# A change to a kernel

A Trainium2 kernel in raw Bass. Each change is traced through the code before it is run; then its result is given, and at the end why.

## The inputs

From the reference program:

~~~python
D_MODEL = 1024
BATCH = 1
SEQ = 512
DEPTH = 1
HEAD_DIM = 64
A_HEADS = D_MODEL // 128
B_HEADS = D_MODEL // 256
C_HEADS = D_MODEL // 256
A_DIM = A_HEADS * HEAD_DIM
B_DIM = B_HEADS * HEAD_DIM
C_DIM = C_HEADS * HEAD_DIM
D_MIX = A_DIM + B_DIM + C_DIM
IN_SPLITS = (A_DIM, A_DIM, A_DIM, A_HEADS, 2 * B_DIM, B_DIM, B_HEADS, B_HEADS, B_DIM, C_DIM, C_DIM, C_DIM, C_DIM)
IN_WIDTH = 3 * A_DIM + A_HEADS + 4 * B_DIM + 2 * B_HEADS + 4 * C_DIM
Q_BLOCK = 128
MLSTM_CHUNK = 64
HGRN_CHUNK = 16
MLSTM_CONV = 4
FFN_CONV = 3
D_FF = ((8 * D_MODEL // 3 + 255) // 256) * 256
EPS = 1e-6
ROPE_THETA = 10000.0
NORM_EPS = 1e-6
DIFF_HEADS = 4
DIFF_HEAD_DIM = 64
DIFF_V_DIM = 2 * DIFF_HEAD_DIM
DIFF_WIDTH = DIFF_HEADS * DIFF_V_DIM
DIFF_QK_COLS = DIFF_HEADS * 2 * DIFF_HEAD_DIM
MLA_HEADS = 4
MLA_NOPE = 128
MLA_ROPE = 64
MLA_V = 128
MLA_Q_RANK = 384
MLA_KV_RANK = 256
MLA_WIDTH = MLA_HEADS * MLA_V
IN_COLS = sum(SPLIT_SIZES)
_drawn_inputs = setup_inputs
def setup_inputs(seed=0):
    out = dict(first_inputs(seed))
    for name, value in second_inputs(seed + 1).items():
        if name != "x":
            out[name + "_2"] = value
    return out
def setup_inputs(seed=0):
    import zlib
    import numpy as np
    out = dict(_drawn_inputs(seed))
    spreads = {}
    factors = {'a_q_g': 5.184,
     'a_k_g': 5.099,
     'out_g': 4.174,
     'norm_ffn_g': 4.647,
     'ffn_conv_b': 4.396,
     'norm_in_2': 3.403,
     'diff_lambda_q1_2': 43.584,
     'diff_lambda_q2_2': 8.0,
     'diff_lambda_k2_2': 8.0,
     'diff_subln_2': 22.538,
     'mla_q_norm_2': 8.0,
     'mla_kv_norm_2': 8.0,
     'diff_lambda_k1_2': 8.0}
    for name, (base, spread) in spreads.items():
        noise = np.random.default_rng([zlib.crc32(name.encode()), seed]).standard_normal(out[name].shape)
        drawn = base * np.exp(spread * noise) if base else spread * noise
        out[name] = __import__('jax').numpy.asarray(drawn.astype(out[name].dtype))
    for name, factor in factors.items():
        out[name] = (out[name] * factor).astype(out[name].dtype)
    return out
~~~

## The kernel

This version passes the check below. Parts that the changes do not touch are left out, as marked.

~~~python
from contextlib import ExitStack
import numpy as np
import concourse.bass as bass
from concourse import mybir
F32 = mybir.dt.float32
F32R = mybir.dt.float32r
BF16 = mybir.dt.bfloat16
I32 = mybir.dt.int32
ACT = mybir.ActivationFunctionType
ALU = mybir.AluOpType
AX = mybir.AxisListType
P = 128
T = 512
NB = T // P
D = 1024
KD = D // P
HD = 64
AH, BH, CH = 8, 4, 4
# ... lines 19 to 22 left out
FHALF = (12, FT - 12)
# ... lines 24 to 30 left out
OFF_AQ, OFF_AK, OFF_AV, OFF_AF, OFF_BQK, OFF_BV, OFF_BI, OFF_BF, OFF_BO, OFF_CQ, OFF_CF, OFF_CI, OFF_CG, _ = (
# ... lines 32 to 35 left out
for _name, _n in [("g_ffn", 8), ("g_in2", 8), ("g_out", 8), ("b_aq", 4), ("b_ak", 4), ("b_bqk", 4),
                  ("b_bo", 2), ("b_cq", 2), ("b_cf", 2), ("b_cg", 2), ("g_cq2", 3), ("g_ckv", 2), ("lb", 2),
                  ("w_bconv", 16), ("g_sub", 1), ("g_aq", 1), ("g_ak", 1), ("b_gate", 1), ("w_fconv", 132),
                  ("b_fconv", 44)]:
# ... lines 40 to 42 left out
for _name, _n in [("ident", 128), ("ones", 128), ("blk", 128), ("neg", 128), ("tri", 128), ("chunk", 128),
                  ("rep", 128), ("win", 96), ("inchunk", 8), ("sel", 8), ("eps", 1), ("freq", 1), ("sign", 1), ("halfpi", 1)]:
# ... lines 45 to 50 left out
        at, n = CCOL[name]
# ... lines 52 to 69 left out
def two_blocks(nc, x_d, w_in_d, b_in_d, w_gate_d, w_out_d, w_up_d, w_down_d, pos_d, w_in2_d, lam_d, w_uq_d, w_ukv_d,
               w_pd_d, w_pm_d, w_out2_d, g_mix_d, g_fin_d, par_d, con_d, out_d):
    ctx = ExitStack()
    with ctx:
        base = 1152
        def sb(name, shape, dt, kib):
            return nc.alloc_sbuf_tensor_at(name, shape, dt, offset=base + int(round(kib * KIB)))
        def sem(name):
            return ctx.enter_context(nc.semaphore(name))
# ... lines 79 to 81 left out
        act_step, dve_step = (sem(n) for n in ("act_step", "dve_step"))
# ... lines 83 to 87 left out
        hg_a, hg_a_used, hg_q, hg_att_s, hg_kdT_mm, hg_kdT_s = (
            sem(n) for n in ("hg_a", "hg_a_used", "hg_q", "hg_att_s", "hg_kdT_mm", "hg_kdT_s"))
        hg_vx, hg_u_mm, hg_u_s, hg_scan, hg_rep_mm, hg_dm, hg_o_mm, hg_n, hg_done = (
            sem(n) for n in ("hg_vx", "hg_u_mm", "hg_u_s", "hg_scan", "hg_rep_mm", "hg_dm", "hg_o_mm", "hg_n", "hg_done"))
        nrm_sq, nrm_mm, nrm_rs, nrm_done, qk_done = (sem(n) for n in ("nrm_sq", "nrm_mm", "nrm_rs", "nrm_done", "qk_done"))
# ... lines 93 to 97 left out
        ya_var, ya_rs, ya_n, ya_hi, ys_hi, y_lo = (sem(n) for n in ("ya_var", "ya_rs", "ya_n", "ya_hi", "ys_hi", "y_lo"))
        n_sq, n_mm, n_rs, col_mm, n_hi, n_lo = (sem(n) for n in ("n_sq", "n_mm", "n_rs", "col_mm", "n_hi", "n_lo"))
        gate_on, gd_z, gm_z, gd_on, gm_on = (sem(n) for n in ("gate_on", "gd_z", "gm_z", "gd_on", "gm_on"))
        zp_zero, conv_g, conv_u, silu_ready, hidden, hid_hi, hid_lo = (
            sem(n) for n in ("zp_zero", "conv_g", "conv_u", "silu_ready", "hidden", "hid_hi", "hid_lo"))
        rot_ready, sin_ready, cos_ready, lam_s, lam_e, lam_done, rope_z, rope_done = (
            sem(n) for n in ("rot_ready", "sin_ready", "cos_ready", "lam_s", "lam_e", "lam_done", "rope_z", "rope_done"))
        dif_s_mm, dif_m, dif_e, dif_c, dif_t_mm, dif_pt, dif_v_mm, dif_o_free = (
# ... lines 106 to 113 stand in the diff
            sem(n) for n in ("ssf_ready", "xo_g", "f_var", "f_rs", "out_act", "out_dve", "out_done"))
        raw_in = [sem(f"raw_in{i}") for i in range(2)]
        tile_done = sem("tile_done")
        ring_free = [sem(f"ring_free{i}") for i in range(2)]
# ... lines 118 to 128 left out
        M = 104
# ... lines 130 to 188 left out
        sdg = sb("sdg", [P, 4, T], F32, M + 50)
# ... lines 190 to 193 left out
        kr = sb("kr", [P, T], F32, M + 96)
# ... lines 195 to 199 left out
        on2 = sb("on2", [P, 4, P], F32, M + 22)
        sq2 = sb("sq2", [P, 4, P], F32, M + 24)
# ... lines 202 to 210 stand in the diff
        latL = [sb(f"latL{i}", [P, T], F32R, M + (82, 84, 86, 88, 116)[i]) for i in range(5)]
        mH = sb("mH", [P, KD, T], F32R, M + 26)
        mL = sb("mL", [P, KD, T], F32R, M + 42)
# ... lines 214 to 222 left out
        bank = [ctx.enter_context(nc.psum_tensor(f"bank{i}", [P, T], F32)) for i in range(6)]
# ... lines 224 to 230 left out
        def sm(n):
            at = sm_at[0]
            sm_at[0] += n
            assert sm_at[0] <= 300
            return small[:, at:at + n]
# ... lines 236 to 239 left out
        gq8 = sm(1)
        colB = sm(32)
        denB, recB = sm(4), sm(4)
        msB, rsB = sm(16), sm(16)
# ... lines 244 to 250 stand in the diff
        nlam = sm(1)
        gsub = sm(1)
        ssf = sm(16)
        sst, rsf = sm(4), sm(4)
# ... lines 255 to 257 left out
        def chunk(name, *areas):
            parts, at = [], 0
            for sources in areas:
                if not isinstance(sources, list):
                    sources = [sources]
                nk, n = sources[0].shape[1], sum(src.shape[2] for src in sources)
# ... lines 264 to 271 left out
        def tile(name, of=None):
            tile_at[name] = len(tiles)
            tiles.append(name)
            if of is not None:
                last_use[chunk_of[of]] = len(tiles) - 1
# ... lines 277 to 287 left out
        def stage(*s):
            order.append(s)
# ... lines 290 to 307 left out
        for kind, at in (("a_q", OFF_AQ), ("a_k", OFF_AK), ("a_v", OFF_AV)):
# ... lines 309 to 311 left out
        def in_tile(kind, i, of):
            tile((kind, i), of)
            stage(kind, i)
# ... lines 315 to 333 left out
        in_tile("c_g", 0, "c_g")
        attend(2)
        stage("gate_math")
        in_tile("c_g", 1, "c_g")
# ... lines 338 to 413 stand in the diff
            tile(("wo_a", j), f"wo_a{j // 4}")
# ... lines 415 to 430 left out
        def down_half(half):
            k0, nk = half * FHALF[0], FHALF[half]
# ... lines 433 to 450 left out
        for kind, at in (("dq", OFF_DQ), ("dk", OFF_DK), ("dv", OFF_DV)):
# ... lines 452 to 459 left out
        for c in range(2):
            in2_chunk(f"dg{c}", [(OFF_DG + 256 * c, 256)])
# ... lines 462 to 508 stand in the diff
            chunk(f"pj{c}", k_pd[:, :, 256 * c:256 * c + 256], k_pm[:, :, 256 * c:256 * c + 256])
            for kind, of in (("gd", f"gd{c}"), ("gm", f"gm{c}"), ("pd", f"pj{c}"), ("pm", f"pj{c}")):
                for i in (2 * c, 2 * c + 1):
                    tile((kind, i), of)
# ... lines 513 to 520 left out
        def upto(name):
            return tile_at[name] + 1
        def bank_free(name):
            return ring_free[tile_at[name] % 2]
        def drains(name):
            return tile_at[name] // 2 + 1
        def at_ring(name):
            return ring[tile_at[name] % 2]
        def v3(ap, b):
            return ap.rearrange("p (a b) -> p a b", b=b)
# ... lines 531 to 537 left out
        def _(sp):
# ... lines 539 to 545 left out
            for c, (name, parts, n) in enumerate(chunks):
# ... lines 547 to 557 left out
                if c == 0:
                    for i, (at, w) in enumerate(((OFF_AV, 512), (OFF_BV, 256), (OFF_CI, 256))):
                        to = (0, 512, 768)[i]
# ... lines 561 to 583 left out
        def _(pe):
# ... lines 585 to 589 left out
            def product(out, pairs, last=True, before=None):
                for n, ((ah, al), (bh, bl)) in enumerate(pairs):
                    if before is not None:
                        before(n)
                    pe.matmul(out, ah, bh, start=(n == 0), stop=False)
                    pe.matmul(out, ah, bl, start=False, stop=False)
                    mm = pe.matmul(out, al, bh, start=False, stop=(last and n == len(pairs) - 1))
                return mm
# ... lines 598 to 602 left out
            def channels(name, of, col, acts, nk=KD, part=0, before=None, turn=0):
                out = open_bank(name)
                wh, wl = weights(of, part)
# ... lines 606 to 609 left out
            def tokens(name, of, i, acts):
                out = open_bank(name)
                wh, wl = weights(of)
# ... lines 613 to 619 left out
            for s in order:
# ... lines 621 to 647 left out
                elif kind == "hg_att":
# ... lines 649 to 651 left out
                    first = 0 if n == 0 else j
# ... lines 653 to 663 left out
                elif kind == "hg_rep":
                    p, hh = s[1:]
# ... lines 666 to 671 left out
                    pe.matmul(bank[2 + hh][:], cc("rep", slice(32 * hh, 32 * hh + LC)), attS[32 * hh:32 * hh + LC, p, :],
                              start=True, stop=True).then_inc(hg_rep_mm, 1)
                elif kind == "hg_u":
# ... lines 675 to 680 stand in the diff
                    for hh in range(2):
                        mm = pe.matmul(bank[4 + n % 2][64 * hh:64 * hh + 64, :], kdT[:, p, b, 64 * hh:64 * hh + 64],
                                       Vx[2 * (n % 2) + hh][:], start=True, stop=True)
# ... lines 684 to 789 left out
                elif kind == "wo_b":
# ... lines 791 to 795 left out
                    wh, wl = weights(f"wo_b{j // 4}")
                    col = P * (j % 4)
                    product(out[:], [((wh[:, k, col:col + P], wl[:, k, col:col + P]), (hH[:, 4 + k, :], hL[:, 4 + k, :])) for k in range(4)],
                            last=False)
# ... lines 800 to 820 left out
                elif kind in ("gate", "up"):
                    def first(k):
                        pe.wait_ge(n_lo, k + 1)
                    channels(s, f"{kind}{s[1] // 2}", P * (s[1] % 2), act, before=first if s == ("gate", 0) else None, turn=KD // 2)
# ... lines 825 to 835 stand in the diff
                    channels(s, f"{kind}{s[1] // 2}", P * (s[1] % 2), act, before=first if s == ("dq", 0) else None)
# ... lines 837 to 843 left out
                elif kind == "lat_norm":
# ... lines 845 to 848 left out
                        mm = pe.matmul(out[:], cc("ones"), latS[n][:], start=(n == which[0]), stop=(n == which[-1]))
# ... lines 850 to 857 stand in the diff
                        st = [(wh[:, k, :], wl[:, k, :]) for k in range(3)]
                    elif kind == "qr":
                        wh, wl = weights("uqr")
                        st = [(wh[:, k, P * i:P * i + P], wl[:, k, P * i:P * i + P]) for k in range(3)]
                    else:
                        wh, wl = weights("ukv")
                        st = [(wh[:, k, 256 * i:256 * i + P], wl[:, k, 256 * i:256 * i + P]) for k in range(2)]
                    first = 3 if kind == "kn" else 0
                    product(out[:], [(w, (latH[first + k][:], latL[first + k][:])) for k, w in enumerate(st)]).then_inc(tile_done, 1)
                elif kind == "mv":
                    b = s[1]
                    out = open_bank(s)
                    wh, wl = weights("ukv")
                    of = [w.rearrange("p k (h n) -> p k h n", h=4) for w in (wh, wl)]
# ... lines 872 to 896 left out
                elif kind in ("dif_v", "mla_v"):
# ... lines 898 to 901 left out
                    pt, o_free, v_mm = (dif_pt, dif_o_free, dif_v_mm) if name == "dif" else (mla_pt, mla_o_free, mla_v_mm)
                    pe.wait_ge(pt, u + 1)
                    if h == 0:
                        if qb >= 2:
                            pe.wait_ge(o_free, qb - 1)
                    if u == 0 and name == "dif":
                        pe.wait_ge(bank_free(("dv", 3)), drains(("dv", 3)))
# ... lines 909 to 911 left out
                    mm.then_inc(v_mm, 1)
# ... lines 913 to 919 stand in the diff
                elif kind == "mla_s":
                    u = s[1]
                    qb, h = mla[u]
                    n = (qb + 1) * P
                    r = slice(64 * (h % 2), 64 * (h % 2) + 64)
                    if u == 0:
                        for b in range(2, 4):
                            pe.wait_ge(bank_free(("mv", b)), drains(("mv", b)))
# ... lines 928 to 934 left out
                elif kind == "mla_t":
# ... lines 936 to 942 left out
                    mm.then_inc(mla_t_mm, 1)
                elif kind in ("pd", "pm"):
# ... lines 945 to 948 left out
                    channels(s, f"pj{i // 2}", P * (i % 2), (oH[:, at:at + 4, :], oL[:, at:at + 4, :]), nk=4, part=0 if kind == "pd" else 1)
                elif kind == "out":
# ... lines 951 to 963 stand in the diff
        @block.scalar
        def _(act):
            steps = [0]
# ... lines 967 to 973 stand in the diff
                    b = s[1]
# ... lines 975 to 978 left out
                    A(var_x[:, b:b + 1], ss_x[:, b:b + 1], ACT.Ln, bias=cc("eps"), scale=1.0 / D).then_inc(act_step, 1)
                    act.wait_ge(act_step, step())
                    A(rs_x[:, b:b + 1], var_x[:, b:b + 1], ACT.Exp, scale=-0.5).then_inc(x_rs, 1)
# ... lines 982 to 1002 left out
                elif kind == "b_o":
                    act.wait_ge(tile_done, upto(s))
                    A(bo[:, s[1], :], at_ring(s)[:], ACT.Sigmoid, bias=pc("b_bo", s[1])).then_inc(bank_free(s), 1)
                elif kind == "gates":
                    act.wait_ge(tile_done, upto(s))
                    A(gz[:], at_ring(s)[0:96, :], ACT.Identity, bias=pc("b_gate", r=slice(0, 96))).then_inc(bank_free(s), 1)
                elif kind == "gate_math":
                    act.wait_ge(bank_free(("gates", 0)), drains(("gates", 0)))
                    A(g1[:], gz[:], ACT.Abs).then_inc(act_step, 1)
                    act.wait_ge(act_step, step())
# ... lines 1013 to 1018 stand in the diff
                    i = s[1]
                    dst, b = {"b_qk": (bqk[:, i, 3:T + 3], "b_bqk"), "a_q": (qT[:, i, :], "b_aq"), "a_k": (kT[:, i, :], "b_ak")}[kind]
                    act.wait_ge(tile_done, upto(s))
# ... lines 1022 to 1031 left out
                elif kind == "hg_u":
                    p, b = s[1:]
                    n = HG["u", p, b]
                    act.wait_ge(hg_u_mm, n + 1)
# ... lines 1036 to 1053 stand in the diff
                    A(scr[n % 2][:], scr[n % 2][:], ACT.Exp, scale=-0.5).then_inc(nrm_rs, 1)
                elif kind == "conv":
                    t = s[1]
                    act.wait_ge(conv_b, t + 1)
                    A(qkB[:, t, :], qkB[:, t, :], ACT.Silu).then_inc(qkB_ready, 1)
# ... lines 1059 to 1062 left out
                elif kind == "yb_norm":
# ... lines 1064 to 1066 left out
                    A(rsB, msB, ACT.Exp, scale=-0.5).then_inc(yb_rs, 1)
                elif kind == "fox_s":
# ... lines 1069 to 1071 left out
                    act.wait_ge(fox_m, u + 1)
                    if u >= 2:
# ... lines 1074 to 1085 stand in the diff
                    i = s[1]
                    src = (bo if i < 2 else cg)[:, i % 2, :]
                    if i == 0:
                        act.wait_ge(bank_free(("yb", 0)), drains(("yb", 0)))
                        act.wait_ge(bank_free(("yb", 1)), drains(("yb", 1)))
                        act.wait_ge(hg_done, 2)
                        act.wait_ge(tile_done, upto(("a_v", 3)))
                    A(hH[:, 4 + i, :], src, ACT.Identity).then_inc(ys_hi, 1)
# ... lines 1094 to 1097 left out
                elif kind == "n_sq":
                    i, j = s[1:]
                    src = ("wo_a", j) if i == 0 else ("down", 1, j)
# ... lines 1101 to 1126 left out
                elif kind == "rope_tables":
# ... lines 1128 to 1132 left out
                    A(lame, lams, ACT.Exp).then_inc(lam_e, 1)
                elif kind in ("dq", "dk", "qr", "kr"):
                    n = {"dq": 0, "dk": 4, "kr": 8, "qr": 9}[kind] + s[1]
                    act.wait_ge(tile_done, upto(s))
                    if n >= 2:
                        act.wait_ge(rope_done, n - 1)
                    z, o = zs[n % 2], at_ring(s)
                    for g in range(4):
# ... lines 1141 to 1150 stand in the diff
                    qb, h = dif[u]
                    n = (qb + 1) * P
# ... lines 1153 to 1155 left out
                    for m in range(2):
                        act.wait_ge(dif_m, 2 * u + m + 1)
                        if m == 0:
                            if u >= 2:
                                act.wait_ge(dif_t_mm, u - 1)
                            if u >= 2:
# ... lines 1162 to 1173 stand in the diff
                    qb = s[1]
                    act.wait_ge(bank_free(s), drains(s))
                    if qb == 0:
                        act.wait_ge(tile_done, upto(("mv", 3)))
                    A(oH[:, 4:8, qb * P:qb * P + P], yt2[:], ACT.Identity).then_inc(o_hi, 1)
                elif kind == "lat":
                    i = s[1]
                    act.wait_ge(bank_free(s), drains(s))
                    A(latS[i][:], lat[i][:], ACT.Square).then_inc(lat_sq, 1)
                elif kind == "lat_norm":
                    i = s[1]
                    act.wait_ge(tile_done, upto(s))
                    if i == 0:
                        act.wait_ge(rope_done, 9)
                    else:
                        act.wait_ge(lat_t, 3)
# ... lines 1190 to 1195 stand in the diff
                elif kind in ("qn", "kn"):
                    act.wait_ge(tile_done, upto(s))
                    A((qn if kind == "qn" else kn)[:, s[1], :], at_ring(s)[:], ACT.Identity, scale=MLA_SCALE if kind == "qn" else 1.0).then_inc(bank_free(s), 1)
                elif kind == "mv":
                    act.wait_ge(tile_done, upto(s))
                    A(mv[:, s[1], :], at_ring(s)[:], ACT.Identity).then_inc(bank_free(s), 1)
# ... lines 1202 to 1210 left out
                elif kind in ("gd", "gm"):
                    i = s[1]
                    act.wait_ge(bank_free(s), drains(s))
                    gate = (sgd if kind == "gd" else sgm)[i % 2][:]
# ... lines 1215 to 1244 left out
        def _(dve):
            steps = [0]
            def step():
                steps[0] += 1
                return steps[0]
            TT, TS, STT, CP = dve.tensor_tensor, dve.tensor_scalar, dve.scalar_tensor_tensor, dve.tensor_copy
            def wide(ap, n):
                return ap.unsqueeze(2).broadcast_to([ap.shape[0], ap.shape[1], n])
            def low(hi, full, dst):
                return TT(dst, full, hi.bitcast(F32), ALU.subtract)
            for s in order:
# ... lines 1256 to 1381 left out
                elif kind == "hg_rep":
                    p, hh = s[1:]
                    n = 2 * p + hh
                    dve.wait_ge(hg_rep_mm, n + 1)
# ... lines 1386 to 1396 stand in the diff
                        c = (2 * p + hh) * HD
                        ins = TT(Vx[2 * (n % 2) + hh][:], ci[:, b, c:c + HD].unsqueeze(1).broadcast_to([P, 8, HD]),
                                 wide(cc("inchunk"), HD), ALU.mult)
                    ins.then_inc(hg_vx, 1)
# ... lines 1401 to 1497 left out
                elif kind == "fox_t":
                    u = s[1]
                    qb, h = fox[u]
                    n = (qb + 1) * P
                    dve.wait_ge(fox_t_mm, u + 1)
# ... lines 1503 to 1509 stand in the diff
                    dve.wait_ge(dve_step, step())
                    if qb >= 1:
                        dve.wait_ge(tile_done, upto(("ya", qb - 1)))
                    TT(on[:], v3(bank[4 + qb % 2][:], HD), wide(recA, HD), ALU.mult).then_inc(fox_o_free, 1)
# ... lines 1514 to 1517 left out
                    dve.wait_ge(dve_step, step())
# ... lines 1519 to 1525 stand in the diff
                    low(hH[:, 0:4, t], yt[:], hL[:, 0:4, t]).then_inc(y_lo, 1)
                    dve.wait_ge(y_lo, 4 + qb + 1)
                elif kind == "y_split":
# ... lines 1529 to 1536 left out
                elif kind == "n_split":
                    i, j = s[1:]
                    src = ("wo_a", j) if i == 0 else ("down", 1, j)
# ... lines 1540 to 1585 left out
                elif kind == "rope_tables":
# ... lines 1587 to 1592 left out
                    parts = [6.28125, float(np.float32(two_pi - 6.28125)), 0.0]
                    parts[2] = float(two_pi - parts[0] - parts[1])
                    magic = 1.5 * 2.0 ** 23
                    for which in range(2):
# ... lines 1597 to 1608 left out
                        src = angT
                        for part in parts:
                            STT(dst[:], turn[:], -part, src[:], ALU.mult, ALU.add).then_inc(dve_step, 1)
                            dve.wait_ge(dve_step, step())
                            src = dst
# ... lines 1614 to 1673 left out
                elif kind == "dif_s":
                    u = s[1]
                    qb, h = dif[u]
                    n = (qb + 1) * P
                    for m in range(2):
# ... lines 1679 to 1685 stand in the diff
                    dve.wait_ge(dif_e, 2 * u + 2)
                    r0, r1 = (rsum2[:, 8 * (qb % 2) + 4 * m + h:8 * (qb % 2) + 4 * m + h + 1] for m in range(2))
                    w, rc = wgt2[:, u % 2:u % 2 + 1], rec2[:, u % 2:u % 2 + 1]
                    dve.reciprocal(rc, r1).then_inc(dve_step, 1)
                    dve.wait_ge(dve_step, step())
                    TS(w, r0, rc, nlam, ALU.mult, ALU.mult).then_inc(dve_step, 1)
# ... lines 1692 to 1697 stand in the diff
                    CP(PT2[u % 2][:, 0:n], bank[2 + u % 2][:, 0:n]).then_inc(dif_pt, 1)
                elif kind == "mla_s":
# ... lines 1700 to 1702 left out
                    dve.wait_ge(mla_s_mm, u + 1)
                    dve.tensor_reduce(nmx[:, u % 4:u % 4 + 1], bank[u % 2][:, 0:n], AX.X, ALU.max, negate=True).then_inc(mla_m, 1)
                elif kind == "mla_t":
                    u = s[1]
                    qb, h = mla[u]
                    n = (qb + 1) * P
                    dve.wait_ge(mla_t_mm, u + 1)
# ... lines 1710 to 1729 stand in the diff
                        dve.wait_ge(dve_step, step())
# ... lines 1731 to 1743 stand in the diff
                        TT(yt2[:], v3(at_ring(s)[:], P), gate[:, :, t], ALU.mult).then_inc(bank_free(s), 1)
                    n = qb + (0 if kind == "yd" else NB)
# ... lines 1746 to 1752 stand in the diff
                        g = pc("g_cq2", n) if i == 0 else pc("g_ckv", n - 3)
                        STT(lat[n][:], lat[n][:], g, rsl[:], ALU.mult, ALU.mult).then_inc(lat_t, 1)
                    for n in ((0, 1, 2), (3, 4))[i]:
                        dve.wait_ge(lat_hi, n + 1)
                        low(latH[n][:], lat[n][:], latL[n][:]).then_inc(lat_lo, 1)
                elif kind in ("pd", "pm"):
# ... lines 1759 to 1762 left out
                    src = (sgd if kind == "pd" else sgm)[i % 2]
# ... lines 1764 to 1808 left out
        at, n = PCOL[name]
# ... lines 1810 to 1813 left out
    for name, at, n in (("b_aq", OFF_AQ, 512), ("b_ak", OFF_AK, 512), ("b_bqk", OFF_BQK, 512), ("b_bo", OFF_BO, 256),
                        ("b_cq", OFF_CQ, 256), ("b_cf", OFF_CF, 256), ("b_cg", OFF_CG, 256)):
# ... lines 1816 to 1826 left out
    for row, at, n in ((0, OFF_AF, AH), (32, OFF_BI, BH), (64, OFF_BF, BH)):
# ... lines 1828 to 1845 left out
~~~

## The check

Each version is built for the chip and then run in the instruction-level simulator with its race detector on. The run must end, and the outputs must be finite and agree with the reference within bounds. A version can fail by a data race, a semaphore race, a deadlock, NaN or inf, wrong values, a read of memory that it has not written, or a refusal by the build. The simulator fills memory that was never written with NaN and refuses most reads of bytes that still belong to an earlier tile.

## Change 1, to the kernel above

~~~diff
--- before.py
+++ after.py
@@ -106,8 +106,8 @@
             sem(n) for n in ("dif_s_mm", "dif_m", "dif_e", "dif_c", "dif_t_mm", "dif_pt", "dif_v_mm", "dif_o_free"))
         yd_var, yd_rs, yd_n = (sem(n) for n in ("yd_var", "yd_rs", "yd_n"))
         lat_sq, lat_mm, lat_rs, lat_t, lat_hi, lat_lo = (sem(n) for n in ("lat_sq", "lat_mm", "lat_rs", "lat_t", "lat_hi", "lat_lo"))
-        mla_s_mm, mla_m, mla_e, mla_t_mm, mla_pt, mla_v_mm, mla_o_free, ym_n = (
-            sem(n) for n in ("mla_s_mm", "mla_m", "mla_e", "mla_t_mm", "mla_pt", "mla_v_mm", "mla_o_free", "ym_n"))
+        mla_s_mm, mla_m, mla_e, mla_t_mm, mla_pt, mla_v_mm, mla_o_free = (
+            sem(n) for n in ("mla_s_mm", "mla_m", "mla_e", "mla_t_mm", "mla_pt", "mla_v_mm", "mla_o_free"))
         o_hi, o_lo = (sem(n) for n in ("o_hi", "o_lo"))
         gated_d, gated_m, merged, m_hi, m_lo = (sem(n) for n in ("gated_d", "gated_m", "merged", "m_hi", "m_lo"))
         ssf_ready, xo_g, f_var, f_rs, out_act, out_dve, out_done = (
@@ -202,9 +202,9 @@
         qn = sb("qn", [P, 4, T], F32, M + 26)
         kn = sb("kn", [P, 4, T], F32, M + 34)
         mv = sb("mv", [P, NB, T], F32, M + 42)
-        qr = sb("qr", [P, 2, T], F32, M + 50)
-        Pm = [sb(f"Pm{i}", [P, T], F32, M + 54 + 2 * i) for i in range(2)]
-        smg = sb("smg", [P, 4, T], F32, M + 108)
+        qr = sb("qr", [P, 2, T], F32, M + 108)
+        Pm = [sb(f"Pm{i}", [P, T], F32, M + 112 + 2 * i) for i in range(2)]
+        smg = sb("smg", [P, 4, T], F32, M + 50)
         latH = [sb(f"latH{i}", [P, T], F32R, M + (66, 68, 70, 72, 102)[i]) for i in range(5)]
         latS = [sb(f"latS{i}", [P, T], F32, M + (66, 68, 70, 72, 102)[i]) for i in range(5)]
         lat = [sb(f"lat{i}", [P, T], F32, M + (82, 84, 86, 88, 116)[i]) for i in range(5)]
@@ -244,7 +244,7 @@
         nmx = sm(4)
         rsum = sm(16)
         recA, msA, rsA = sm(8), sm(8), sm(8)
-        rsum2, rec2, wgt2 = sm(16), sm(4), sm(2)
+        rsum2, rec2, rec4, wgt2 = sm(16), sm(2), sm(4), sm(2)
         ms2, rs2 = sm(4), sm(4)
         lams = sm(2)
         lame = sm(2)
@@ -338,76 +338,92 @@
         stage("hg_att_out")
         stage("hg_kdT", 0)
         stage("hg_kdT", 1)
+        stage("conv", 0)
         in_tile("c_i", 0, "c_i")
+        stage("gate_exp")
+        def each(kind, p, parts):
+            for i in parts:
+                stage(kind, p, i)
+        each("hg_vx", 0, (0, 1))
+        in_tile("c_i", 1, "c_i")
+        each("hg_u", 0, (0, 1))
+        each("hg_vx", 0, (2, 3))
         stage("gate_cols")
-        stage("conv", 0)
-        in_tile("c_i", 1, "c_i")
-        def values(p, blocks):
-            for b in blocks:
-                stage("hg_u", p, b)
-        def spread(p):
-            for hh in range(2):
-                stage("hg_rep", p, hh)
-        values(0, (0, 1))
-        spread(0)
+        each("hg_rep", 0, (0, 1))
         in_tile("b_v", 0, "b_v")
-        values(0, (2, 3))
+        each("hg_u", 0, (2, 3))
         stage("hg_scan", 0)
+        stage("conv", 1)
         in_tile("b_v", 1, "b_v")
-        stage("conv", 1)
+        each("hg_vx", 1, (0, 1))
+        in_tile("a_q", 0, "a_q0")
         stage("hg_o", 0)
-        in_tile("a_q", 0, "a_q0")
+        stage("hg_sq", 0)
+        stage("conv", 2)
+        in_tile("a_q", 1, "a_q0")
         stage("hg_y", 0)
-        values(1, (0, 1))
-        in_tile("a_q", 1, "a_q0")
-        values(1, (2, 3))
-        spread(1)
+        each("hg_u", 1, (0, 1))
+        each("hg_vx", 1, (2, 3))
+        in_tile("a_q", 2, "a_q1")
+        each("hg_u", 1, (2, 3))
+        each("hg_rep", 1, (0, 1))
         stage("hg_scan", 1)
-        in_tile("a_q", 2, "a_q1")
-        stage("conv", 2)
+        stage("conv", 3)
+        in_tile("a_q", 3, "a_q1")
+        in_tile("a_k", 0, "a_k0")
         stage("hg_o", 1)
-        in_tile("a_q", 3, "a_q1")
+        stage("hg_sq", 1)
+        in_tile("a_k", 1, "a_k0")
         stage("hg_y", 1)
-        stage("conv", 3)
-        for i in range(8):
-            kind, t = ("a_k", "a_v")[i // 4], i % 4
-            in_tile(kind, t, f"{kind}{t // 2}")
-            if i % 2 == 0:
-                stage("ml", i // 2)
-            else:
-                stage("ml_o", i // 2)
+        stage("qk_sq", 0)
+        stage("ml", 0)
+        rest = [("a_k", 2, "a_k1"), ("a_k", 3, "a_k1")] + [("a_v", i, f"a_v{i // 2}") for i in range(4)] + [("b_o", i, "b_o") for i in range(2)]
+        for i, (kind, t, of) in enumerate(rest):
+            in_tile(kind, t, of)
             stage("qk_norm", i)
-        stage("yb_norm")
+            if i + 1 < 8:
+                stage("qk_sq", i + 1)
+            if i < BH:
+                stage("ml_o", i)
+            if i + 1 < BH:
+                stage("ml", i + 1)
+            if i == BH:
+                stage("yb_norm")
         for half in range(2):
             chunk(f"wo_b{half}", k_out[:, 4:8, 512 * half:512 * half + 512])
         for half in range(2):
             chunk(f"wo_a{half}", k_out[:, 0:4, 512 * half:512 * half + 512])
-        fill = [[("b_o", 0)], [("b_o", 1)], [("yb", 0), ("yb", 1)], [("y_split", i) for i in range(4)]]
-        fill += [[("wo_b", j)] for j in range(KD)]
-        fill_at = dict(zip((1, 4, 7, 8, 10, 13, 16, 19, 22, 25, 28), fill))
-        fill_of = {"b_o": lambda j: "b_o", "yb": lambda j: None, "wo_b": lambda j: f"wo_b{j // 4}"}
-        def fillers(group):
-            for f in group:
-                if f[0] in fill_of:
-                    tile(f, fill_of[f[0]](f[1]))
-                stage(*f)
         fox = [(qb, h) for qb in range(NB) for h in range(AH)]
-        for u in range(len(fox)):
-            if u == 0:
-                stage("fox_s", 0)
-            if u + 1 < len(fox):
-                stage("fox_s", u + 1)
-            fillers(fill_at.get(u, []))
-            stage("fox_t", u)
-            if u >= 1:
-                stage("fox_v", u - 1)
-            if u % AH == 2 and u > AH:
-                tile(("ya", u // AH - 1))
-                stage("ya", u // AH - 1)
-        stage("fox_v", len(fox) - 1)
-        fillers(fill[-1])
-        tile(("ya", NB - 1))
-        stage("ya", NB - 1)
+        def attention(name, heads, norm, fill_at):
+            n = NB * heads
+            for u in range(n + 7):
+                if u < n:
+                    stage(name + "_s", u)
+                if name == "dif" and 1 <= u < n + 1:
+                    stage(name + "_c", u - 1)
+                if 2 <= u < n + 2:
+                    stage(name + "_t", u - 2)
+                if 3 <= u < n + 3:
+                    stage(name + "_v", u - 3)
+                    if (u - 3) % heads == heads - 1:
+                        stage(norm + "_n", (u - 3) // heads)
+                if u >= 5 and (u - 5) % heads == heads - 1 and (u - 5) // heads < NB:
+                    tile((norm, (u - 5) // heads))
+                    stage(norm, (u - 5) // heads)
+                for f in fill_at.get(u, []):
+                    if f[0] in no_tile:
+                        stage(*f)
+                    elif len(f) == 3:
+                        in_tile(*f)
+                    else:
+                        tile(f)
+                        stage(*f)
+        no_tile = ("y_split", "gate_act", "lat_t")
+        def wo_b(*js):
+            return [("wo_b", j, f"wo_b{j // 4}") for j in js]
+        attention("fox", AH, "ya", {
+            1: [("yb", 0), ("yb", 1)], 2: [("y_split", i) for i in range(4)], 6: wo_b(0), 10: wo_b(1), 14: wo_b(2), 19: wo_b(3),
+            24: wo_b(4), 34: wo_b(5, 6), 37: wo_b(7)})
         def sums(i, j):
             stage("n_sum", i, j)
         for j in range(KD):
@@ -462,47 +478,20 @@
         in2_chunk("cq0", [(OFF_CQ2, 256)])
         in2_chunk("cq1", [(OFF_CQ2 + 256, P)], [(OFF_KR, 64)] * 2)
         in2_chunk("ckv", [(OFF_CKV, 256)])
-        dif = [(qb, h) for qb in range(NB) for h in range(4)]
-        def attention(name, units, tag, fill_at):
-            for u in range(len(units)):
-                if u == 0:
-                    stage(name + "_s", 0)
-                if u + 1 < len(units):
-                    stage(name + "_s", u + 1)
-                for f in fill_at.get(u, []):
-                    if f[0] == "lat_norm":
-                        tile(f)
-                        stage(*f)
-                    else:
-                        in_tile(*f)
-                stage(name + "_t", u)
-                if u >= 1:
-                    stage(name + "_v", u - 1)
-                if u % 4 == 2 and u > 4:
-                    tile((tag, u // 4 - 1))
-                    stage(tag, u // 4 - 1)
-            stage(name + "_v", len(units) - 1)
-            tile((tag, NB - 1))
-            stage(tag, NB - 1)
-        lats = [("lat", i, ("cq0", "cq0", "cq1", "ckv", "ckv")[i]) for i in range(5)]
-        attention("dif", dif, "yd", {
-            0: [("dg", 0, "dg0")], 1: [("dg", 1, "dg0")], 3: [("dg", 2, "dg1")], 4: [("dg", 3, "dg1")], 6: lats[0:1], 8: lats[1:2],
-            9: lats[2:3], 11: [("kr", 0, "cq1")], 12: [("lat_norm", 0)], 13: lats[3:4], 14: lats[4:5], 15: [("lat_norm", 1)]})
         chunk("uqn", *[k_uq[:, :, h, 0:128] for h in range(4)])
         chunk("uqr", [k_uq[:, :, h, 128:192] for h in range(4)])
         chunk("ukv", k_ukv)
-        for i in range(4):
-            in_tile("qn", i, "uqn")
-        for i in range(2):
-            in_tile("qr", i, "uqr")
-        for i in range(4):
-            in_tile("kn", i, "ukv")
-        for i in range(4):
-            in_tile("mv", i, "ukv")
         for c in range(2):
             in2_chunk(f"mg{c}", [(OFF_MG + 256 * c, 256)])
-        mla = [(qb, h) for qb in range(NB) for h in range(4)]
-        attention("mla", mla, "ym", {u: [("mg", i, f"mg{i // 2}")] for i, u in enumerate((0, 1, 3, 4))})
+        dif = mla = [(qb, h) for qb in range(NB) for h in range(4)]
+        lats = [("lat", i, ("cq0", "cq0", "cq1", "ckv", "ckv")[i]) for i in range(5)]
+        attention("dif", 4, "yd", {
+            0: [("dg", 0, "dg0")], 1: [("dg", 1, "dg0")], 2: [("dg", 2, "dg1")], 3: [("dg", 3, "dg1")], 4: [("gate_act", "dg")],
+            5: lats[0:1], 7: lats[1:2], 8: lats[2:3], 10: [("kr", 0, "cq1")], 11: lats[3:4], 12: [("lat_norm", 0)], 13: lats[4:5],
+            14: [("lat_t", 0)], 15: [("lat_norm", 1)], 17: [("lat_t", 1)],
+            18: [("qn", i, "uqn") for i in range(4)] + [("qr", 0, "uqr"), ("qr", 1, "uqr")] + [("kn", i, "ukv") for i in range(4)],
+            20: [("mv", i, "ukv") for i in range(4)]})
+        attention("mla", 4, "ym", {0: [("mg", 0, "mg0")], 1: [("mg", 1, "mg0")], 2: [("mg", 2, "mg1")], 3: [("mg", 3, "mg1")], 4: [("gate_act", "mg")]})
         for c in range(4):
             chunk(f"gd{c}", k_in2[:, :, OFF_GD + 256 * c:OFF_GD + 256 * c + 256])
             chunk(f"gm{c}", k_in2[:, :, OFF_GM + 256 * c:OFF_GM + 256 * c + 256])
@@ -675,6 +664,8 @@
                     p, b = s[1:]
                     n = HG["u", p, b]
                     pe.wait_ge(hg_kdT_s, 2)
+                    if n == NB:
+                        pe.wait_ge(nrm_rs, 1)
                     pe.wait_ge(hg_vx, n + 1)
                     if n >= 2:
                         pe.wait_ge(hg_u_s, n - 1)
@@ -825,11 +816,12 @@
                 elif kind == "down":
                     half, j = s[1:]
                     k0, nk = half * FHALF[0], FHALF[half]
-                    pe.wait_ge(hid_lo, k0 + nk)
+                    def first(k):
+                        pe.wait_ge(hid_lo, k0 + k + 1)
                     out = open_bank(s)
                     wh, wl = weights(f"down{half}{j}")
                     product(out[:], [((wh[:, k, :], wl[:, k, :]), (hidH[:, (k0 + k) % HSLOT, :], hidL[:, (k0 + k) % HSLOT, :]))
-                                     for k in range(nk)]).then_inc(tile_done, 1)
+                                     for k in range(nk)], before=first if j == 0 else None).then_inc(tile_done, 1)
                 elif kind in ("dq", "dk", "dg", "mg", "gd", "gm"):
                     def first(k):
                         pe.wait_ge(n_lo, KD + k + 1)
@@ -850,8 +842,8 @@
                     mm.then_inc(tile_done, 1)
                 elif kind in ("qn", "qr", "kn"):
                     i = s[1]
-                    if kind == "qn" and i == 0:
-                        pe.wait_ge(lat_lo, 5)
+                    if i == 0:
+                        pe.wait_ge(lat_lo, 5 if kind == "kn" else 3)
                     out = open_bank(s)
                     if kind == "qn":
                         wh, wl = weights("uqn", i)
@@ -913,7 +905,7 @@
                 elif kind in ("yd", "ym"):
                     qb = s[1]
                     out = open_bank(s)
-                    pe.wait_ge((yd_n if kind == "yd" else ym_n), qb + 1)
+                    pe.wait_ge(yd_n if kind == "yd" else mla_o_free, qb + 1)
                     for h in range(4):
                         mm = pe.transpose(out[:, h * P:h * P + P], on2[:, h, :], ident)
                     mm.then_inc(tile_done, 1)
@@ -951,13 +943,14 @@
                     c, i = s[1:]
                     out = open_bank(s)
                     wh, wl = weights(f"w_out2{c}")
-                    if c == 0 and i == 0:
-                        pe.wait_ge(m_lo, KD)
+                    def first(k):
+                        pe.wait_ge(m_lo, k + 1)
                     for e in range(2):
                         b = 2 * i + e
                         t = slice(b * P, b * P + P)
                         to = out[:, 256 * e:256 * e + 256]
-                        product(to, [((mH[:, k, t], mL[:, k, t]), (wh[:, k, :], wl[:, k, :])) for k in range(KD)], last=False)
+                        product(to, [((mH[:, k, t], mL[:, k, t]), (wh[:, k, :], wl[:, k, :])) for k in range(KD)], last=False,
+                                before=first if (c, i, e) == (0, 0, 0) else None)
                         for j in range(2):
                             mm = pe.matmul(out[:, 256 * e + P * j:256 * e + P * j + P], xT[:, 2 * c + j, t], ident, start=False, stop=(j == 1))
                     mm.then_inc(tile_done, 1)
@@ -967,7 +960,14 @@
             def step():
                 steps[0] += 1
                 return steps[0]
-            A = act.activation
+            loaded = [None]
+            def A(out, src, func, **more):
+                home = {ACT.Exp: "natural_log_exp_and_others", ACT.Ln: "natural_log_exp_and_others", ACT.Silu: "silu_and_others",
+                        ACT.Sin: "silu_and_others", ACT.Sigmoid: "sigmoid_and_others"}.get(func)
+                if home is not None and home != loaded[0]:
+                    loaded[0] = home
+                    act.preload_act_table_set(home)
+                return act.activation(out, src, func, **more)
             for s in order:
                 kind = s[0]
                 if kind == "x_norm":
@@ -1013,6 +1013,7 @@
                     A(g1[:], g1[:], ACT.Exp, scale=-1.0).then_inc(act_step, 1)
                     act.wait_ge(act_step, step())
                     A(g1[:], g1[:], ACT.Ln, bias=1.0).then_inc(gate_ln, 1)
+                elif kind == "gate_exp":
                     act.wait_ge(gate_m, 1)
                     A(g3[32:36, :], g3[32:36, :], ACT.Exp, scale=-1.0).then_inc(gate_rows, 1)
                 elif kind in ("b_qk", "a_q", "a_k"):
@@ -1036,18 +1037,21 @@
                     if p == 1:
                         act.wait_ge(hg_o_mm, 1)
                     A(U[:, :, 8 * b:8 * b + 8], bank[4 + n % 2][:].rearrange("p (c e) -> p e c", e=HD), ACT.Identity).then_inc(hg_u_s, 1)
-                elif kind in ("hg_y", "qk_norm"):
-                    i = s[1]
-                    n = i + (2 if kind == "qk_norm" else 0)
+                elif kind in ("hg_sq", "qk_sq"):
+                    i = s[1]
+                    n = i + (2 if kind == "qk_sq" else 0)
                     if n >= 2:
                         act.wait_ge(nrm_done, n - 1)
-                    if kind == "hg_y":
+                    if kind == "hg_sq":
                         act.wait_ge(hg_o_mm, i + 1)
                         src = bank[i][:]
                     else:
                         src = (qT if i < 4 else kT)[:, i % 4, :]
-                        act.wait_ge(bank_free(("a_q" if i < 4 else "a_k", i % 4)), drains(("a_q" if i < 4 else "a_k", i % 4)))
+                        of = ("a_q" if i < 4 else "a_k", i % 4)
+                        act.wait_ge(bank_free(of), drains(of))
                     A(scr[n % 2][:], src, ACT.Square).then_inc(nrm_sq, 1)
+                elif kind in ("hg_y", "qk_norm"):
+                    n = s[1] + (2 if kind == "qk_norm" else 0)
                     act.wait_ge(nrm_mm, n + 1)
                     A(scr[n % 2][:], bank[4][:], ACT.Ln, bias=cc("eps"), scale=1.0 / HD).then_inc(act_step, 1)
                     act.wait_ge(act_step, step())
@@ -1074,12 +1078,14 @@
                         act.wait_ge(fox_t_mm, u - 1)
                     A(Pf[u % 2][:, 0:n], bank[u % 2][:, 0:n], ACT.Exp, bias=nmx[:, u % 4:u % 4 + 1],
                       accum_out=rsum[:, 8 * (qb % 2) + h:8 * (qb % 2) + h + 1]).then_inc(fox_e, 1)
-                elif kind == "ya":
+                elif kind == "ya_n":
                     qb = s[1]
                     act.wait_ge(ya_var, qb + 1)
                     A(msA, msA, ACT.Ln).then_inc(act_step, 1)
                     act.wait_ge(act_step, step())
                     A(rsA, msA, ACT.Exp, scale=-0.5).then_inc(ya_rs, 1)
+                elif kind == "ya":
+                    qb = s[1]
                     act.wait_ge(bank_free(s), drains(s))
                     A(hH[:, 0:4, qb * P:qb * P + P], yt[:], ACT.Identity).then_inc(ya_hi, 1)
                 elif kind == "y_split":
@@ -1141,10 +1147,10 @@
                         f = g ^ 1
                         ins = A(z[32 * g:32 * g + 32, :], o[32 * f:32 * f + 32, :], ACT.Identity)
                     ins.then_inc(rope_z, 1)
-                elif kind in ("dg", "mg"):
-                    i = s[1]
-                    act.wait_ge(bank_free(s), drains(s))
-                    gate = (sdg if kind == "dg" else smg)[:, i, :]
+                elif kind == "gate_act":
+                    for i in range(4):
+                        act.wait_ge(bank_free((s[1], i)), drains((s[1], i)))
+                    gate = (sdg if s[1] == "dg" else smg)[:]
                     A(gate, gate, ACT.Silu).then_inc(gate_on, 1)
                 elif kind == "dif_s":
                     u = s[1]
@@ -1162,12 +1168,14 @@
                                 act.wait_ge(dif_c, u - 1)
                         A(P2[2 * (u % 2) + m][:, 0:n], bank[m][:, 0:n], ACT.Exp, bias=nmx[:, 2 * (u % 2) + m:2 * (u % 2) + m + 1],
                           accum_out=rsum2[:, 8 * (qb % 2) + 4 * m + h:8 * (qb % 2) + 4 * m + h + 1]).then_inc(dif_e, 1)
-                elif kind == "yd":
+                elif kind == "yd_n":
                     qb = s[1]
                     act.wait_ge(yd_var, qb + 1)
                     A(ms2, ms2, ACT.Ln).then_inc(act_step, 1)
                     act.wait_ge(act_step, step())
                     A(rs2, ms2, ACT.Exp, scale=-0.5).then_inc(yd_rs, 1)
+                elif kind == "yd":
+                    qb = s[1]
                     act.wait_ge(bank_free(s), drains(s))
                     A(oH[:, 0:4, qb * P:qb * P + P], yt2[:], ACT.Identity).then_inc(o_hi, 1)
                 elif kind == "ym":
@@ -1190,6 +1198,8 @@
                     A(rsl[:], at_ring(s)[:], ACT.Ln, bias=cc("eps"), scale=1.0 / (384, 256)[i]).then_inc(bank_free(s), 1)
                     act.wait_ge(bank_free(s), drains(s))
                     A(rsl[:], rsl[:], ACT.Exp, scale=-0.5).then_inc(lat_rs, 1)
+                elif kind == "lat_t":
+                    i = s[1]
                     for n in ((0, 1, 2), (3, 4))[i]:
                         act.wait_ge(lat_t, n + 1)
                         A(latH[n][:], lat[n][:], ACT.Identity).then_inc(lat_hi, 1)
@@ -1386,11 +1396,13 @@
                     if p >= 1:
                         dve.wait_ge(hg_o_mm, p)
                     TT(Dm[hh][:], v3(bank[2 + hh][:], P), cc("chunk").unsqueeze(1).broadcast_to([P, NB, P]), ALU.mult).then_inc(hg_dm, 1)
-                elif kind == "hg_u":
+                elif kind == "hg_vx":
                     p, b = s[1:]
                     n = HG["u", p, b]
                     if n >= 2:
                         dve.wait_ge(hg_u_mm, n - 1)
+                    of = ("c_i", b // 2)
+                    dve.wait_ge(bank_free(of), drains(of))
                     if n == 0:
                         dve.wait_ge(hg_a_used, LC)
                     for hh in range(2):
@@ -1503,7 +1515,7 @@
                     if u >= 2:
                         dve.wait_ge(fox_v_mm, u - 1)
                     CP(PTs[u % 2][:, 0:n], bank[2 + u % 2][:, 0:n]).then_inc(fox_pt, 1)
-                elif kind == "ya":
+                elif kind == "ya_n":
                     qb = s[1]
                     dve.wait_ge(fox_v_mm, AH * (qb + 1))
                     dve.reciprocal(recA, rsum[:, 8 * (qb % 2):8 * (qb % 2) + 8]).then_inc(dve_step, 1)
@@ -1519,7 +1531,11 @@
                     TS(msA, msA, 1.0 / HD, EPS, ALU.mult, ALU.add).then_inc(ya_var, 1)
                     dve.wait_ge(ya_rs, qb + 1)
                     TT(on[:], on[:], wide(rsA, HD), ALU.mult).then_inc(ya_n, 1)
+                elif kind == "ya":
+                    qb = s[1]
                     dve.wait_ge(tile_done, upto(s))
+                    if qb >= 1:
+                        dve.wait_ge(ya_hi, qb)
                     TT(yt[:], v3(at_ring(s)[:], P), wide(pc("g_out", 0, 4), P), ALU.mult).then_inc(bank_free(s), 1)
                     dve.wait_ge(ya_hi, qb + 1)
                     t = slice(qb * P, qb * P + P)
@@ -1679,7 +1695,7 @@
                         dve.wait_ge(dif_s_mm, 2 * u + m + 1)
                         dve.tensor_reduce(nmx[:, 2 * (u % 2) + m:2 * (u % 2) + m + 1], bank[m][:, 0:n], AX.X, ALU.max,
                                           negate=True).then_inc(dif_m, 1)
-                elif kind == "dif_t":
+                elif kind == "dif_c":
                     u = s[1]
                     qb, h = dif[u]
                     n = (qb + 1) * P
@@ -1692,6 +1708,10 @@
                     dve.wait_ge(dve_step, step())
                     a, b = P2[2 * (u % 2)], P2[2 * (u % 2) + 1]
                     STT(a[:, 0:n], b[:, 0:n], w, a[:, 0:n], ALU.mult, ALU.add).then_inc(dif_c, 1)
+                elif kind == "dif_t":
+                    u = s[1]
+                    qb, h = dif[u]
+                    n = (qb + 1) * P
                     dve.wait_ge(dif_t_mm, u + 1)
                     if u >= 2:
                         dve.wait_ge(dif_v_mm, u - 1)
@@ -1710,20 +1730,19 @@
                     if u >= 2:
                         dve.wait_ge(mla_v_mm, u - 1)
                     CP(PT2[u % 2][:, 0:n], bank[2 + u % 2][:, 0:n]).then_inc(mla_pt, 1)
-                elif kind in ("yd", "ym"):
+                elif kind in ("yd_n", "ym_n"):
                     qb = s[1]
-                    o_free, v_mm = (dif_o_free, dif_v_mm) if kind == "yd" else (mla_o_free, mla_v_mm)
+                    own = kind == "yd_n"
+                    o_free, v_mm = (dif_o_free, dif_v_mm) if own else (mla_o_free, mla_v_mm)
                     dve.wait_ge(v_mm, 4 * (qb + 1))
-                    at = (8 if kind == "yd" else 4) * (qb % 2)
-                    dve.reciprocal(rec2, rsum2[:, at:at + 4]).then_inc(dve_step, 1)
-                    dve.wait_ge(dve_step, step())
-                    if qb >= 1:
-                        dve.wait_ge(tile_done, upto((kind, qb - 1)))
-                    elif kind == "ym":
-                        dve.wait_ge(tile_done, upto(("yd", NB - 1)))
-                    TT(on2[:], v3(bank[4 + qb % 2][:], P), wide(rec2, P), ALU.mult).then_inc(o_free, 1)
+                    at = (8 if own else 4) * (qb % 2)
+                    dve.reciprocal(rec4, rsum2[:, at:at + 4]).then_inc(dve_step, 1)
+                    dve.wait_ge(dve_step, step())
+                    if qb >= 1 or not own:
+                        dve.wait_ge(tile_done, upto(("yd" if own else "ym", qb - 1) if qb >= 1 else ("yd", NB - 1)))
+                    TT(on2[:], v3(bank[4 + qb % 2][:], P), wide(rec4, P), ALU.mult).then_inc(o_free, 1)
                     dve.wait_ge(o_free, qb + 1)
-                    if kind == "yd":
+                    if own:
                         TT(sq2[:], on2[:], on2[:], ALU.mult).then_inc(dve_step, 1)
                         dve.wait_ge(dve_step, step())
                         dve.tensor_reduce(ms2, sq2[:], AX.X, ALU.add).then_inc(dve_step, 1)
@@ -1731,13 +1750,13 @@
                         TS(ms2, ms2, 1.0 / P, EPS, ALU.mult, ALU.add).then_inc(yd_var, 1)
                         dve.wait_ge(yd_rs, qb + 1)
                         TT(on2[:], on2[:], wide(rs2, P), ALU.mult).then_inc(yd_n, 1)
-                    else:
-                        dve.engine_nop().then_inc(ym_n, 1)
+                elif kind in ("yd", "ym"):
+                    qb = s[1]
                     dve.wait_ge(tile_done, upto(s))
                     t = slice(qb * P, qb * P + P)
                     gate = sdg if kind == "yd" else smg
                     first = 0 if kind == "yd" else 4
-                    dve.wait_ge(gate_on, 4 if kind == "yd" else 8)
+                    dve.wait_ge(gate_on, 1 if kind == "yd" else 2)
                     if kind == "yd":
                         STT(yt2[:], v3(at_ring(s)[:], P), gsub, gate[:, :, t], ALU.mult, ALU.mult).then_inc(bank_free(s), 1)
                     else:
@@ -1746,7 +1765,7 @@
                     dve.wait_ge(o_hi, n + 1)
                     low(oH[:, first:first + 4, t], yt2[:], oL[:, first:first + 4, t]).then_inc(o_lo, 1)
                     dve.wait_ge(o_lo, n + 1)
-                elif kind == "lat_norm":
+                elif kind == "lat_t":
                     i = s[1]
                     dve.wait_ge(lat_rs, i + 1)
                     for n in ((0, 1, 2), (3, 4))[i]:
~~~

### Trace

**Step 1. Inventory, in diff order.**
1. Semaphore `ym_n` is removed.
2. `qr` moves to M+108 and `Pm` to M+112/114. `smg` moves to M+50, which is the address of `sdg`.
3. `rec2` shrinks to 2 columns and `rec4` (4 columns) is new.
4. First-block schedule: stages `gate_exp`, `hg_vx`, `hg_sq` and `qk_sq` are new, and `gate_cols`, `conv`, `ml` and `b_o` move. A shared `attention` adds `*_n`, `dif_c`, `gate_act` and `lat_t`.
5. Second-block schedule: `qn`, `qr`, `kn` and `mv` move into dif steps 18 and 20.
6. PE: `hg_u` waits `nrm_rs`; `down` and `out` wait per k; `qn`/`qr`/`kn` wait `lat_lo` 3, 3, 5; `ym` waits `mla_o_free`.
7. ACT: a wrapper `A` preloads table sets, and several stages are split.
8. DVE: `hg_vx`, `ya_n`, `dif_c`, `yd_n`/`ym_n` and `lat_t` are split out. `gate_on` thresholds become 1 and 2.

**Step 2. `ym_n` removed.** The on2 write is `TT(on2[:], ...).then_inc(o_free, 1)`, and PE waits `mla_o_free, qb + 1`. For mla nothing rewrites on2 between that TT and the transpose. For qb=0 the TT waits for tile `("yd", 3)`, for qb=1 for `("ym", 0)`. The old nop carried nothing else.

**Step 3. Does `smg` on `sdg` lose live data?** Each is 4·512·4 = 8 KiB, M+50..58. The last sdg reader is DVE `yd` qb=3, at dif step u=20 ((20-5)%4 = 3). It ends in `dve.wait_ge(o_lo, n + 1)`. The mg drain comes from mla step 0, later on the same engine; ACT waits for that drain through `bank_free`. mL spans M+42..58 and also covers it, but the merge follows `ym` 3, which ends in the same kind of wait. Closed.

**Step 4. `qr` at M+108..112 and `Pm` at M+112..116.** `lat[4]` starts at M+116, so there is no overlap there. qr is written after tile `("qr",0)`, and PE issues that tile after `dif_v` 15 (step 18, v index 15). Matmuls complete in program order, so PE readers of any dif buffer in that range are finished. Whether a rope table lies in that range is in left-out lines. Pm is written only in `mla_s`, later still.

**Step 5. qn, kn and mv earlier.** qn (M+26) and kn (M+34) are written by ACT after their tiles, again behind `dif_v` 15. mv at step 20 follows the `yd` 3 tile in that step. sq2 is M+24..26, clear of qn. `qn` needs latents 0..2: `lat_lo` 3. `kn` needs 3 and 4: `lat_lo` 5. `lat_t` 0 and 1 stand at 14 and 17, before 18.

**Step 6. Does the deeper pipeline deadlock?** At dif step u the order is s(u), c(u-1), t(u-2), v(u-3). ACT in s(u) waits `dif_t_mm` u-1, meaning t(u-2), which PE issues after its own s(u).
- u=2: ACT waits t(0). PE s(2) needs banks 0 and 1, emptied by the exps of s(1). PE t(0) needs c(0), which DVE did in step 1. No fill lies between s and t. PE proceeds and ACT is released.
- u=9: ACT waits `dif_t_mm` 8, so t(7), whose c(7) was step 8.
- u=15: t(13) needs c(13), step 14.

The fox and mla loops have the same shape without c. Drain: fox runs u to 38 with `ya` at 12, 20, 28, 36; dif and mla run to 22 with the last output at 20.

**Step 7. Small columns under the deeper pipeline.** dif nmx slot 2·(u%2)+m: DVE's c(u-2) waits `dif_e, 2 * u + 2` in step u-1, before s(u) rewrites the slot. `rec2[:, u%2]` stays inside 2 columns, and the four-wide reciprocal uses `rec4`. rsum2 in mla: qb=2 starts at u=8 and rewrites columns 0..3, which `ym_n` 0 read at step 6. ACT s(8) waits `mla_m` 9, issued by DVE after that reciprocal's `dve_step` wait. This closes without an ACT stage in `ym_n`. The `small` total against 300 grows by two and cannot be formed from the printed lines.

**Step 8. PSUM banks 4 and 5.** `dif_v` for qb=2 waits `o_free` 1, which `yd_n` 0 gave at step 6; v(8) is at step 11. `mla_v` 0 reuses bank 4, last read by `yd_n` 2. PE already passed `yd_n` 3 and 4 for its transposes, each after the bank read. For fox, `ya_n` 0 at u=10 precedes v(16) at 19.

**Step 9. The `hg_vx` split.** n=0,1 precede `hg_u` 0,1. Writing n=2 waits `hg_u_mm` 1, n=4 waits 3, n=7 waits 6; all are staged earlier. ci is now guarded by `bank_free(("c_i", b // 2))`. Formerly `hg_vx` for n=4 also implied that DVE had passed `hg_y` 0, so that bank[4] was read. Now vx(1,0) is earlier, and `if n == NB: pe.wait_ge(nrm_rs, 1)` replaces it: Exp follows the Ln that read bank[4]. n=6 waits `hg_u_s` 5. The same implication may have covered `gate_cols`, now after `hg_u` 0 and 1; its bank and waits are left out.

**Step 10. `gate_exp`.** ACT now reaches the `gate_m` wait after conv 0 and c_i 0. The consumer of `gate_rows` is left out; the natural one, `gate_cols`, is staged later.

**Step 11. Norm chain.** `qk_sq` i+1 is n=i+3 and waits `nrm_done` i+2, produced through qk_norm i-1. At i=0 it waits 2, both hg norms; at i=6 it waits 8, through qk_norm 5. `qk_sq` 4 needs a_k 0, staged before the loop; `qk_sq` 7 needs a_k 3, staged at i=1. ml/ml_o still alternate 0,0,1,1..., and yb_norm at i=4 follows ml_o 3.

**Step 12. Tiles and sizes.** Three-tuples go to `in_tile`, pairs to `tile` plus stage, and `no_tile` names only to stage. Chunk use order stays dg, cq0, cq1, ckv, uqn, uqr, ukv, mg. b_o now precedes yb, so y_split's yb waits still imply b_o is done.

**Step 13. Per-k waits.** `down` half 0 j=0 waits `hid_lo` 1..12; half 1 waits 13 upward. Later j follow on PE. `out` waits `m_lo` 1..8 in its first product, and every later product follows on PE.

**Step 14. `gate_act`.** One Silu over four tiles waits all four drains and gives `gate_on` 1, then 2. It is staged at 4, `yd`/`ym` 0 at 8.

**Step 15. Table sets.** Exp and Ln share a set, as the Trainium skill's table-set section states. The Trainium skill does not say which set holds Sin. Identity appears in every set as filler, by the same section; Square is not listed there. Nothing printed contradicts the wrapper.

**Step 16. Weighing.** No printed line gives a fault. The riskiest new access is `qr` and `qn` written while dif is still finishing, closed by `act.wait_ge(tile_done, upto(s))` behind `dif_v` 15. The remaining doubt is the moved `gate_cols`, the occupants of M+108, and the Sin set. The forecast is a pass.

Verdict before the run: it passes the check (chance of passing: 72 in 100).

### Result

The version passed the check.

## Why change 1 passed

A near version failed with a data race:

~~~text
RaceCondition: Single-core race (core 0)
READ(ci_88) without proper synchronization with prior op WRITE(ci_88) which is DVE instruction #104, but this READ is only synchronized with DVE instructions through #102.
Prior Instruction I-8349 : DVE TensorTensor wait:S[tile_done]>=20 out=[dt.float32@ci_88_set:[[1024, 128], [1, 512]]] in=[dt.float32@ring1_set:[[512, 128], [1, 512]], dt.float32@bias_t_90_set+768:[[1024, 128], [0, 2], [1, 256]]] op=AluOpType.add  update:S[ring_free1]++1
[cut]
~~~

From that version to this one:

~~~diff
--- before.py
+++ after.py
@@ -1402,4 +1402,6 @@
                     if n >= 2:
                         dve.wait_ge(hg_u_mm, n - 1)
+                    of = ("c_i", b // 2)
+                    dve.wait_ge(bank_free(of), drains(of))
                     if n == 0:
                         dve.wait_ge(hg_a_used, LC)
~~~

The easiest place to break was the new early stage `hg_vx`. In the new order `in_tile("c_i", 0, "c_i")` is followed, after `gate_exp`, by `each("hg_vx", 0, (0, 1))`. DVE therefore reads `ci[:, b, c:c + HD]` soon after its own drain wrote it. This version waits first: `of = ("c_i", b // 2)`, then `dve.wait_ge(bank_free(of), drains(of))`.

The near version differs only by those two lines. Its message names the unfenced write as DVE #104: it outputs 512 columns of `ci_88` from offset 0, which fits tile c_i 0 (blocks 0 and 1), and its update is `S[ring_free1]++1`. That semaphore is the one the added line waits on. The reader is not named; likely it is the `TT(Vx[...])` of `hg_vx` 0, 0, which otherwise waits only on `hg_a_used`.

The message counts the read as synchronized with DVE only through #102, so, if the reader is that `TT` on DVE, program order alone did not cover write #104. The Trainium skill's VectorE page agrees: the DRAIN does not make a same-engine read-after-write safe. In the kernel before the change, `gate_cols`, `conv` 0 and c_i 1 stood between the c_i 0 write and this read; their DVE waits are largely left out, so the exact one that protected it cannot be named.

The trace in hindsight. The forecast was right. Step 9 decided it: it quotes the guard `bank_free(("c_i", b // 2))` on `ci`, exactly what the near version lacks. It did not say why the move made the guard necessary, and step 16 ranked `qr` and `qn` as the riskiest access instead. Recounted: `hg_vx` n=2, 4, 7 wait `hg_u_mm` 1, 3, 6; the fox outputs fall at 12, 20, 28, 36; the columns taken by the changed `rsum2, rec2` line grow from 22 to 24. Steps 4, 9 and 10 rested on left-out lines for M+108, `gate_cols` and the reader of `gate_rows`, and step 15 on an unstated set for Sin. The pass settles these for the simulator's check only; the chip run is not run.

To carry over. When a stage that reads an SBUF buffer is moved close behind the same VectorE engine's write of it, check that a wait which shows that write complete, such as one on the semaphore which that write increments, or an explicit drain stands between them, since program order on VectorE does not cover the read.
